# A change to a kernel

A Trainium2 kernel in Tile. Each change is traced through the code before it is run; then its result is given, and at the end why.

## The inputs

From the reference program:

~~~python
D_MODEL = 1024
BATCH = 1
SEQ = 512
DEPTH = 1
DEC_BATCH = 8
DEC_SEQ = 1
PAST_LEN = 1024
PAGE_SIZE = 128
N_HEADS = 8
HEAD_DIM = 64
KV_HEADS = 2
GQA_GROUP = N_HEADS // KV_HEADS
D_ATTN = N_HEADS * HEAD_DIM
D_CONV = D_MODEL - D_ATTN
D_KV = KV_HEADS * HEAD_DIM
CMP_BLOCK = 32
CMP_STRIDE = 16
CMP_RATIO = CMP_BLOCK // CMP_STRIDE
CMP_HIDDEN = HEAD_DIM
SLC_BLOCK = 64
SLC_TOPN = 16
N_LOCAL_BLOCKS = 2
WINDOW = 512
FORCED_SCORE = 1e4
CONV_WIDTH = 31
N_EXPERT_GROUPS = 4
EXPERTS_PER_GROUP = 8
N_EXPERTS = N_EXPERT_GROUPS * EXPERTS_PER_GROUP
D_EXPERT = 256
MOE_TOPK = 2
Q_BLOCK = 128
EPS = 1e-6
NEG_INF = -1e30
D_IN = D_ATTN + 6 * D_KV + 3 * N_HEADS + 2 * D_CONV
kernel_name = 'hymba_nsa_conformer_hmoe_step'
~~~

The reference program's inputs, by name, type and shape:

~~~text
x_prompt: float32 [1, 512, 1024]
x_sample: float32 [8, 1, 1024]
cache_cmp_kv: float32 [1, 80, 128, 2, 2, 64]
cache_slc_kv: float32 [1, 80, 128, 2, 2, 64]
state_win_kv: float32 [1, 8, 512, 2, 2, 64]
state_conv: float32 [1, 8, 30, 512]
page_table: int32 [8, 8]
c_prompt: float32 [1, 1024]
c_sample: float32 [8, 1024]
norm1_g: float32 [1, 1024]
w_ada: float32 [1, 1024, 6144]
b_ada: float32 [1, 6144]
w_in: float32 [1, 1024, 2328]
w_cmp1: float32 [1, 2, 32, 64, 64]
pos_cmp: float32 [1, 2, 32, 64]
w_cmp2: float32 [1, 2, 64, 64]
w_dw: float32 [1, 31, 512]
b_dw: float32 [1, 512]
conv_ln_g: float32 [1, 512]
conv_ln_b: float32 [1, 512]
g_attn_out: float32 [1, 512]
g_conv_out: float32 [1, 512]
w_out: float32 [1, 1024, 1024]
norm2_g: float32 [1, 1024]
w_group: float32 [1, 1024, 4]
b_group: float32 [1, 4]
w_router: float32 [1, 1024, 32]
b_router: float32 [1, 32]
w_gate: float32 [1, 32, 1024, 256]
w_up: float32 [1, 32, 1024, 256]
w_down: float32 [1, 32, 256, 1024]
final_g: float32 [1024]
~~~

## The kernel

This version passes the check below. Parts that the changes do not touch are left out, as marked.

~~~python
from contextlib import ExitStack
import ml_dtypes
import numpy as np
import concourse.bass as bass
import concourse.tile as tile
from concourse import mybir
F32 = mybir.dt.float32
BF16 = mybir.dt.bfloat16
F32R = mybir.dt.float32r
I32 = mybir.dt.int32
AF = mybir.ActivationFunctionType
ALU = mybir.AluOpType
# ... lines 13 to 17 left out
SEQ, D, NB, DH, NE, DE = 512, 1024, 8, 64, 32, 256
NT = SEQ + NB
# ... lines 20 to 28 left out
PLAN = ",c0,spread gn im sel,,,c1,k0 n cp,,,mc,,sn n3 n1 n0 n2,k1 rw,,,nq,,,,,,,,,,,,,cs,"
# ... lines 30 to 47 left out
def _consts():
# ... lines 49 to 72 left out
    for k, v in c.items():
        if v is None:
# ... lines 75 to 103 left out
def layout(x):
# ... lines 105 to 120 left out
    wd = x["w_dw"][0].reshape(31, 4, 128).transpose(2, 0, 1).reshape(128, 124)
    col = lambda v: v.reshape(4, 128).T
    gat = x["g_attn_out"].reshape(2, 4, 64).transpose(0, 2, 1).reshape(128, 4)
    vec = np.concatenate([wd] + [col(x[k]) for k in ("b_dw", "conv_ln_g", "conv_ln_b", "g_conv_out")] + [gat], 1)
# ... lines 125 to 160 left out
def body(tc, I, O, dbg=lambda *a: None):
    nc = tc.nc
    es = ExitStack()
    def pool(name, bufs=1, **kw):
        return es.enter_context(tc.tile_pool(name=name, bufs=bufs, **kw))
    V, S, G, PE, SP = nc.vector, nc.scalar, nc.gpsimd, nc.tensor, nc.sync
# ... lines 167 to 186 left out
    def evac(out, in_, scale=None, eng=None):
        if eng is None:
            eng = "VS"[turn[0] % 2]
            turn[0] += 1
        if eng == "S":
            mark["S"] = S.activation(out, in_, AF.Copy, scale=1.0 if scale is None else scale)
        elif scale is None:
# ... lines 194 to 207 left out
    CI = cp.tile([128, _EARLY], F32, name="CI")
# ... lines 209 to 225 left out
    ident, sel = CI[:, 0:128], CI[:, 128:256]
# ... lines 227 to 230 left out
    def load_raw(kind, pr, hs=(0, 1)):
# ... lines 232 to 240 left out
    def early(what, k):
# ... lines 242 to 260 left out
        else:
            mark["G"] = G.dma_start(CA[:, :nca], I["consts"][:, _EARLY:])
            with tc.issue_after(mark["G"].ins):
# ... lines 264 to 296 left out
    class Comp:
# ... lines 298 to 300 left out
        def flip(self, h, sp, R):
# ... lines 302 to 304 left out
            for c in range(2):
                p = tps("cT", (128, 4, n))
                for j in range(4):
                    s8, k = 2 * sp + j // 2, j % 2
                    PE.transpose(p[:, j, :], R[b:b + n, c, k, 2 * s8:2 * s8 + 2, :], ident[b:b + n, b:b + n])
# ... lines 310 to 356 left out
    hTp = [[page(f"h{nm}{j}", PW)[:, :4 * NT].rearrange("p (c t) -> p c t", c=4).bitcast(F32R) for j in range(2)] for nm in "TL"]
    hT = [[hTp[s][c // 4][:, c % 4] for c in range(8)] for s in range(2)]
    jx = page("jx")[:, 0:1024]
    def norm_x(i):
        with tc.issue_after(mark["S"].ins):
# ... lines 362 to 378 left out
    def load_in(nm, src, n, eng):
        t = wiraw.get(nm)
        if t is None:
# ... lines 382 to 398 left out
    for j in range(len(units) + 2):
# ... lines 400 to 417 left out
        if j == 3:
            with tc.issue_after(mark["V"].ins), tc.issue_after(mark["S"].ins):
# ... lines 420 to 425 left out
        for c in range(8):
            if AS[c] == j:
                with tc.issue_after(mark["PE"].ins):
# ... lines 429 to 443 left out
    def input_tile(i):
        for hh in range(2):
            p = tps("xT")
            for j in range(4):
                c = 4 * hh + j
                PE.transpose(p[:, 128 * j:128 * j + 128], xns[i][:, 128 * c:128 * c + 128], ident)
            full = mid("hx")
            for j in range(4):
                c = 4 * hh + j
                o, s_ = full[:, 128 * j:128 * j + 128], p[:, 128 * j:128 * j + 128]
                if j < JV:
                    V.tensor_scalar(o, s_, AT[:, c, 8:9], BT[:, c, 8:9], op0=ALU.mult, op1=ALU.add)
                else:
                    S.activation(o, s_, AF.Identity, scale=AT[:, c, 8:9], bias=BT[:, c, 8:9])
            split_h(full.rearrange("p (c t) -> p c t", c=4), hh, 128 * i, 128 * i + 128)
# ... lines 459 to 466 left out
    u2 = page("u2", PW)[:, :4 * NT].rearrange("p (b t) -> p b t", b=4)
    y = page("y", PW)[:, :4 * NT].rearrange("p (b t) -> p b t", b=4)
# ... lines 469 to 471 left out
    with tc.issue_after(mark["V"].ins):
# ... lines 473 to 480 left out
    def gated(blk):
# ... lines 482 to 484 left out
        for w in (1, 0):
            for c in range(8):
                for h, (a, b) in enumerate(halves):
# ... lines 488 to 490 left out
        for h, (a, b) in enumerate(halves):
# ... lines 492 to 497 left out
    def conv(blk):
# ... lines 499 to 502 left out
        for k in range(29, -1, -1):
            s_ = 30 - k
            V.scalar_tensor_tensor(yb[:, s_:CVS], ub[:, :CVS - s_], w(k), yb[:, s_:CVS], op0=ALU.mult, op1=ALU.add)
            if CVS < 512:
                t = e2.tile([128, 512 - CVS], F32, name="cvt", tag="cvt", bufs=4)
                S.activation(t, ub[:, CVS - s_:512 - s_], AF.Copy, scale=w(k))
                G.tensor_tensor(yb[:, CVS:512], yb[:, CVS:512], t, op=ALU.add)
    def load_state():
        with tc.issue_after(mark["SP"].ins):
# ... lines 512 to 516 left out
    def state_part():
# ... lines 518 to 521 left out
        with tc.issue_after(mark["SP"].ins):
# ... lines 523 to 526 left out
    def conv_new():
        pu = tps("put", (38, 512))
        for blk in range(4):
            PE.transpose(pu[:, 128 * blk:128 * blk + 128], u2[:, blk, 482:520], ident)
# ... lines 531 to 535 left out
    def fold(sq, eng, out=None):
        eng.tensor_tensor(sq[:, 0:2], sq[:, 0:2], sq[:, 2:4], op=ALU.add)
        out = sq[:, 0] if out is None else out
# ... lines 539 to 542 left out
        PE.matmul(p, sq, one, start=True, stop=True)
# ... lines 544 to 551 left out
    def centre():
        for h, (a, b) in enumerate(halves):
# ... lines 554 to 568 left out
    def normed():
        prb = acc("prb")
        for i in range(4):
            PE.matmul(prb[:, 128 * i:128 * i + 128], rv_[:, i:i + 1].to_broadcast([128, 128]), ident, start=True, stop=True)
        prs = tps("prs", (128, 8))
        PE.matmul(prs, rv_[:8, 4:5].to_broadcast([8, 128]), ident[:8, :8], start=True, stop=True)
# ... lines 575 to 667 left out
    for j, o in enumerate((6, 7)):
# ... lines 669 to 681 left out
    qT = page("qT", PW)[:, :4 * NT].rearrange("p (g t) -> p g t", g=4)
# ... lines 683 to 687 left out
    for g in range(4):
        pq = [acc("pq0"), acc("pq1")]
        for c in range(8):
            for h, (a, b) in enumerate(halves):
# ... lines 692 to 694 left out
        for h, (a, b) in enumerate(halves):
# ... lines 696 to 707 left out
        if g == CN:
            with tc.issue_after(op.ins):
# ... lines 710 to 713 left out
    for pr in range(4):
# ... lines 715 to 730 left out
    def softmax(P, gcol):
# ... lines 732 to 735 left out
        if gcol is None:
# ... lines 737 to 741 left out
        for pr in range(4):
# ... lines 743 to 764 left out
    def gates_new():
        pkn = tps("pkn", (128, 128))
        PE.transpose(pkn, kvs[:, 0:128], ident)
# ... lines 768 to 776 left out
        for pr in range(4):
# ... lines 778 to 780 left out
    def mix_compressed():
        V.tensor_scalar(Pc, Pc, gs[:, 0:1], None, op0=ALU.mult)
        pcT = tps("pcT", (128, 128))
        PE.transpose(pcT, Pc, ident)
        PcT = mid("PcT", 128)
        evac(PcT, pcT)
        for pr in range(4):
# ... lines 788 to 813 left out
    def keys_turned(br):
        p = tps("kTp")
        for i in range(4):
            PE.transpose(p[:, 128 * i:128 * i + 128], kv12[:, br, i, 0:128], ident)
# ... lines 818 to 821 left out
    def scores(kind, n, mask, noff):
# ... lines 823 to 830 left out
        for sb in range(n // 4):
            pS = acc("pS")
            for pr in range(4):
                pT = tps("pT")
                for j in range(4):
                    PE.transpose(pT[:, 128 * j:128 * j + 128], row(kind, pr, 4 * sb + j)[:, 0].rearrange("p k d -> p (k d)"), ident)
                kT = mid("kT")
                evac(kT, pT, None, kte.pop(0))
# ... lines 839 to 852 left out
    def mix(kind, P, n):
        for sb in range(n // 4):
            pT = tps("pT")
            for j in range(4):
                o = 512 * sb + 128 * j
                PE.transpose(pT[:, 128 * j:128 * j + 128], P[:, o:o + 128], ident)
            PT = mid("PT").rearrange("p (a b) -> p a b", a=4)
            evac(PT.rearrange("p a b -> p (a b)"), pT)
# ... lines 861 to 864 left out
    T = dict(spread=spread, im=block_scores, sel=selection, gn=gates_new, sn=scores_new, mc=mix_compressed, c0=lambda: chunks(0),
             c1=lambda: chunks(1), rw=router_weights, cp=compressed_prompt, k0=lambda: keys_turned(0), k1=lambda: keys_turned(1),
             n=normed, n0=lambda: normed_block(0), n1=lambda: normed_block(1), n2=lambda: normed_block(2), n3=lambda: normed_block(3),
             nq=normed_square, cs=conv_stats)
# ... lines 869 to 888 left out
    PE.transpose(pnT, Pn, ident)
    PnT = mid("PnT", 128)
    evac(PnT, pnT)
    for pr in range(4):
        PE.matmul(po[32 * pr:32 * pr + 32, :], PnT[:, 32 * pr:32 * pr + 32], kvs[:, 128:256], start=False, stop=True)
    nw = O[8][0].rearrange("b (n s) c k d -> b n s (c k d)", s=8)
    for pr in range(4):
# ... lines 896 to 902 left out
    PE.transpose(poT, osb, ident)
# ... lines 904 to 929 left out
    with tc.issue_after(mark["V"].ins):
        V.tensor_copy(idb, ident)
# ... lines 932 to 934 left out
    hrow = dr.tile([NT, 1024], F32, name="hrow")
    xrow = dr.tile([SEQ, 1024], F32, name="xrow")
    yrow = dr.tile([4 * NT, 512], F32, name="yrow")
# ... lines 938 to 940 left out
    with tc.issue_after(mark["V"].ins):
# ... lines 942 to 974 left out
    for br in range(2):
        for k, (r, r_) in enumerate(ends):
            S.activation(KS[r, k, br], KF[r, br], AF.Copy)
            S.activation(KS[r_, k, br], KF[r, br], AF.Copy)
        for k, (r, r_) in enumerate(ends):
            V.tensor_tensor(KL[r, br], KF[r, br], KS[r, k, br], op=ALU.subtract)
    def split_q(i):
        t = slice(128 * i, 128 * i + 128)
        for k, (r, r_) in enumerate(ends):
# ... lines 984 to 1013 left out
    def first(out, x, n, m, s_):
# ... lines 1015 to 1017 left out
        V.tensor_reduce(s_, t, axis=AX.X, op=ALU.max)
        if out is not None:
            V.tensor_scalar(out, t, s_, None, op0=ALU.is_equal)
    def choose(i):
# ... lines 1022 to 1040 left out
        before = order[:order.index(i)]
        for n, a in enumerate(before):
# ... lines 1043 to 1088 left out
    def project(i, n):
# ... lines 1090 to 1099 left out
        for j in range(4):
            PE.transpose(p[:, 128 * j:128 * j + 128], xh[:, 128 * j:128 * j + 128], ident)
        xT = mid("x1T")
        evac(xT, p, eng="S")
        yield
        plg[i] = tps("plg", (128, 36))
        for c in range(4):
            PE.matmul(plg[i], xT[:, 128 * c:128 * c + 128], wA[:, 4 * n + c, :], start=(c == 0), stop=(c == 3))
# ... lines 1108 to 1146 left out
    def fill(n=None):
        if n is None:
# ... lines 1149 to 1153 left out
    for i in range(4):
# ... lines 1155 to 1177 left out
        for br in (1, 2):
# ... lines 1179 to 1209 left out
            for kt in range(i + 1):
                PT = []
                for k in range(2):
                    pT = tps("pTp")
                    for g in range(4):
                        PE.transpose(pT[:, 128 * g:128 * g + 128], P[k][:, g, 128 * kt:128 * kt + 128], ident)
                    PT.append(mid("PTp"))
                    evac(PT[k], pT, None, "VS"[k])
# ... lines 1218 to 1242 left out
        for k in range(2):
            pT = tps("pTc", (32, 4, 128))
            for g in range(4):
                PE.transpose(pT[:, g, :], Pc[:, k, g, :], ident)
            PT = mid("PTc")
            evac(PT[:32].rearrange("p (g t) -> p g t", g=4), pT)
# ... lines 1249 to 1265 left out
    for n, i in enumerate(order):
        PE.matmul(pct, Cb[:, i, :], onb[:, 0:1], start=(n == 0), stop=(n == 4))
    for n, i in enumerate(order):
# ... lines 1269 to 1285 left out
    with tc.issue_after(mark["V"].ins):
# ... lines 1287 to 1296 left out
    with tc.issue_after(mark["V"].ins):
# ... lines 1298 to 1322 left out
    for s_ in range(2):
        gi = V.tensor_scalar(gix[64 * s_:64 * s_ + 64], ge[64 * s_:64 * s_ + 64, :, s_], BIG, None, op0=ALU.add)
    rest = ExitStack()
    rest.enter_context(tc.issue_after(gi.ins))
    pe = eb[0:32, 0]
    V.tensor_tensor(pe, pos[0:32], ident[0:32, 0:32], op=ALU.mult)
    V.tensor_reduce(t8[0:32, 0, 0:1], pe, axis=AX.X, op=ALU.add)
    V.tensor_scalar(pe[:, :NE - NF], K("eio")[0:32, NF:32], t8[0:32, 0, 0:1], None, op0=ALU.is_equal)
    pex = tps("pex", (1, NE - NF))
    PE.matmul(pex, K("pio")[0:32], pe[:, :NE - NF], start=True, stop=True)
    exi = cp.tile([1, NE - NF], I32, name="exi")
    V.tensor_copy(exi, pex)
    for a in range(5):
        PE.matmul(pb[:, 1, :], Rs[:, a, 1], BO[:, 0, 2 * a + 1], start=(a == 0), stop=(a == 4))
    t6 = box(NBLK)
    V.tensor_scalar(t6, pb[:, 1], 2.0, K("half"), op0=ALU.mult, op1=ALU.add)
    V.scalar_tensor_tensor(six, pb[:, 0], 4.0, t6, op0=ALU.mult, op1=ALU.add)
    fl = cp.tile([128, 2, NBLK], F32, name="fl")
    V.tensor_scalar(fl[:, 0], pb[:, 0], SEQ - BIG, None, op0=ALU.is_lt)
    V.tensor_scalar(fl[:, 1], pb[:, 0], SEQ - BIG, None, op0=ALU.is_ge)
    V.tensor_tensor(lg[:, :, 0:4], lg[:, :, 0:4], sm[:, 0].unsqueeze(2).to_broadcast([128, 5, 4]), op=ALU.subtract)
    S.activation(lg[:, :, 0:4], lg[:, :, 0:4], AF.Exp)
    V.tensor_reduce(sm[:, 3], lg[:, :, 0:4], axis=AX.X, op=ALU.add)
    V.tensor_tensor(sm[:, 4], sm[:, 2], sm[:, 1], op=ALU.subtract)
    S.activation(sm[:, 4], sm[:, 4], AF.Exp)
    V.scalar_tensor_tensor(sm[:, 5], sm[:, 4], 1.0, sm[:, 3], op0=ALU.add, op1=ALU.mult)
    w2 = rk[:, 0].rearrange("p (i j) -> p i j", j=2)
    V.reciprocal(w2[:, :, 0], sm[:, 5])
    V.tensor_tensor(w2[:, :, 1], w2[:, :, 0], sm[:, 4], op=ALU.mult)
    for f in range(3):
        h_ = box(10, half_=True)
        V.tensor_copy(h_, rk[:, 0])
        if f < 2:
            V.tensor_tensor(rk[:, 0], rk[:, 0], h_, op=ALU.subtract)
        F = BO[:, 1 + f] if f < 2 else small("F2", 5 * NBLK).bitcast(BF16).rearrange("p (a b) -> p a b", a=10)
        V.tensor_tensor(F, BO[:, 0], h_.unsqueeze(2).to_broadcast([128, 10, NBLK]), op=ALU.mult)
        for a in range(10):
            lastw = PE.matmul(pb[:, 2, :], Rs[:, a // 2, a % 2], F[:, a], start=(f == 0 and a == 0), stop=(f == 2 and a == 9))
    V.tensor_copy(wtb, pb[:, 2])
    xe = small("xe", MAXX * 16).bitcast(BF16).rearrange("p (a b) -> p a b", b=32)
    xr = small("xr", 2 * MAXX).rearrange("p (a b) -> p a b", a=2)
    xi = K("blk")[:, :MAXX]
    V.tensor_scalar(ov, ov, -1.0, None, op0=ALU.mult)
    V.tensor_tensor(xe, ov[:, 0:32].unsqueeze(1).to_broadcast([128, MAXX, 32]), xi.unsqueeze(2).to_broadcast([128, MAXX, 32]), op=ALU.is_le)
    V.tensor_reduce(xr[:, 0], xe, axis=AX.X, op=ALU.add)
    V.tensor_scalar(xr[:, 1], xi, ov[:, 32:33], 64.0, op0=ALU.is_ge, op1=ALU.mult)
    V.scalar_tensor_tensor(xr[:, 0], xr[:, 0], -1.0, xr[:, 1], op0=ALU.add, op1=ALU.add)
    xix = cp.tile([128, MAXX], I32, name="xix")
    V.tensor_scalar(xix, xr[:, 0], 128.0, K("pio"), op0=ALU.mult, op1=ALU.add)
    nxi = cp.tile([1, 1], I32, name="nxi")
    V.tensor_copy(nxi, ov[0:1, 32:33])
    rest.close()
    dbg("gix", gix)
    dbg("six", six)
    dbg("wtb", wtb)
    xg, xTs = [A2b, B2b], h2b
    m5h, mt = (cp.tile([128, 512], F32, name=nm, tag=tg) for nm, tg in (("m5h", "c3"), ("mt", "c4")))
    for h in range(2):
        SP.dma_start(m5h[64 * h:64 * h + 64], mrow[3:4, 512 * h:512 * h + 512].to_broadcast([64, 512]))
    def at(W):
        g, u, d = W
        return g.rearrange("p (c f) -> p c f", c=8), u.rearrange("p (c f) -> p c f", c=8), d.rearrange("p (c n) -> p c n", c=2)
    def weights(j):
        if j < NF:
            return at(ahead[j])
        e = nc.values_load(exi[0:1, j - NF:j - NF + 1], engines=[mybir.EngineType.SP], min_val=0, max_val=NE - 1,
                           skip_runtime_bounds_check_because="the positions are a permutation of the experts")
        W = [page(f"eg{j}"), page(f"eu{j}"), page(f"ed{j}")]
        for t, nm in zip(W, ("WG", "WU", "WD")):
            SP.dma_start(t, I[nm][bass.ds(e * 128, 128)])
        return at(W)
    def left(x):
        W = spare[x % len(spare)]
        for t, nm in zip(W, ("WG", "WU", "WD")):
            G.indirect_dma_start(out=t, out_offset=None, in_=I[nm],
                                 in_offset=bass.IndirectOffsetOnAxis(ap=xix[:, x:x + 1], axis=0), bounds_check=NE * 128 - 1, oob_is_err=False)
        return at(W)
    def gather(pr):
        G.indirect_dma_start(out=xg[pr % 2], out_offset=None, in_=hrow[:, :],
                             in_offset=bass.IndirectOffsetOnAxis(ap=gix[:, pr:pr + 1], axis=0), bounds_check=NT - 1, oob_is_err=False)
    def turned(pr, hh):
        if hh == 0 and pr + 1 not in asked:
            gather(pr + 1)
        x = xg[pr % 2]
        xT = xTs[pr % 2].rearrange("p (c t) -> p c t", c=8)
        p = tps("xTp")
        for j in range(4):
            c = 4 * hh + j
            with tc.issue_after(lastw.ins) if pr == 0 else ExitStack():
                PE.transpose(p[:, 128 * j:128 * j + 128], x[:, 128 * c:128 * c + 128], ident)
        evac(xT[:, 4 * hh:4 * hh + 4].rearrange("p a b -> p (a b)"), p)
    def up(b, W, cs):
        s_ = b % 2
        xT = xTs[b // 2 % 2].rearrange("p (c t) -> p c t", c=8)
        if b not in pgus:
            pgus[b] = acc("pgu", (128, 256))
        for c in cs:
            for h, w in enumerate(W[:2]):
                PE.matmul(pgus[b][64 * h:64 * h + 64, :], xT[:, c, 64 * s_:64 * s_ + 64], w[:, c, :], start=(c == 0), stop=(c == 7))
    def hidden(b):
        pgu = pgus.pop(b)
        hd = hds[b] = small("hd")
        S.activation(hd[64:128], pgu[0:64], AF.Silu)
        V.tensor_tensor(hd[64:128], pgu[64:128], hd[64:128], op=ALU.mult)
    def flip(b):
        hd = hds.pop(b)
        pT = tps("hTp", (128, 2, 64))
        for c in range(2):
            PE.transpose(pT[:, c, :], hd[64:128, 128 * c:128 * c + 128], ident[64:128, 64:128])
        hTs_[b] = small("hTe", 128).rearrange("p (c t) -> p c t", c=2)
        evac(hTs_[b], pT, eng="V")
    def down(b, wd):
        hT_ = hTs_.pop(b)
        pd = acc("pd")
        for c in range(2):
            for h in range(2):
                PE.matmul(pd[64 * h:64 * h + 64, :], hT_[:, c, :], wd[:, c, 512 * h:512 * h + 512], start=(c == 0), stop=(c == 1))
        ot = mid("ot")
# ... lines 1441 to 1447 stand in the diff
    def run(blocks, asks):
        before = None
        for n, (b, W) in enumerate(blocks):
            W = W()
            if n == 0:
                turned(b // 2, 0)
                turned(b // 2, 1)
            up(b, W, range(0, UP))
            if before:
                flip(before[0])
            up(b, W, range(UP, 8))
            if b % 2 and n + 1 < len(blocks):
                turned(b // 2 + 1, 0)
            hidden(b)
            if before:
                down(*before)
            if b % 2 and n + 1 < len(blocks):
                turned(b // 2 + 1, 1)
            before = b, W[2]
        flip(before[0])
        down(*before)
    pgus, hds, hTs_, scat = {}, {}, {}, []
    asked = {0, OV0 // 2, NBLK // 2}
    gather(0)
    fetch(3 * NF - sum(PRE) - sum(FI))
    todo = []
    for j in range(NE):
        hold = {}
        for _ in range(2 if NF <= j < NF + HV else 1):
            todo.append((len(todo), lambda j=j, hold=hold: hold.setdefault(0, hold.get(0) or weights(j))))
    run(todo, asked)
    gfq = cp.tile([128, 256], F32, name="gfq", tag="c1")
    with tc.issue_after(mark["S"].ins):
        S.dma_start(gfq, I["GFQ"])
    gfb = page("gf")[:, 0:1024]
    SP.dma_start(gfb, I["GF"])
    xt = [page("xt0"), page("xt1")]
    for i in range(4):
        SP.dma_start(half(xt[i // 2], i % 2), xrow[128 * i:128 * i + 128])
    spare = [[page(f"sg{j}"), page(f"su{j}"), page(f"sd{j}")] for j in range(3)]
    nxv = nc.values_load(nxi[0:1, 0:1])
    with tc.If(nxv > 0):
        gather(OV0 // 2)
        run([(b, lambda b=b: left(b - OV0)) for b in range(OV0, NBLK)], asked)
    ry = yrow.rearrange("(t a) f -> t (a f)", a=4)
    ssf = cp.tile([128, 8], F32, name="ssf")
    rsf = cp.tile([128, 8], F32, name="rsf")
    ysq = mid("ysq").rearrange("p (a f) -> p a f", a=2)
    V.memset(ysq, 0.0)
    yt = [page(f"yt{i}") for i in range(4)]
    for i in range(4):
        for j in range(2):
            SP.dma_start(half(yt[i], j), ry[128 * i:128 * i + 128, 1024 * j:1024 * j + 1024])
        if i == 1:
            for q in range(4):
                SP.dma_start(ysq[32 * q:32 * q + 8].rearrange("p a (c j) -> p (a c) j", c=8),
                             ry[512:520].rearrange("b (x r j) -> b x r j", r=4, j=32)[:, :, q])
    fs = small("fs")
    def total(i):
        t, t1, x = half(yt[i], 0), half(yt[i], 1), half(xt[i // 2], i % 2)
        (G if i in GT else V).tensor_tensor(x, x, t, op=ALU.add)
        n = 1024 // TH[i]
        for h in range(TH[i]):
            c = slice(n * h, n * h + n)
            op = V.tensor_tensor(t[:, c], x[:, c], t1[:, c], op=ALU.add)
            S.activation(t1[:, c], t[:, c], AF.Square, scale=1.0 / 32, accum_out=ssf[:, 2 * i + h:2 * i + h + 1])
        r = rsf[:, i:i + 1]
        if TH[i] == 2:
            V.scalar_tensor_tensor(r, ssf[:, 2 * i:2 * i + 1], EPS, ssf[:, 2 * i + 1:2 * i + 2], op0=ALU.add, op1=ALU.add)
        else:
            V.tensor_scalar(r, ssf[:, 2 * i:2 * i + 1], EPS, None, op0=ALU.add)
        G.tensor_tensor(r, r, mh[:, 0:1], op=ALU.pow)
        return op
    def final(i):
        n = 1024 // TF[i]
        for h in range(TF[i]):
            c = slice(n * h, n * h + n)
            t = half(yt[i], 0)[:, c]
            if i in GF_:
                S.activation(t, t, AF.Copy, scale=rsf[:, i:i + 1])
                G.tensor_tensor(t, t, gfb[:, c], op=ALU.mult)
            else:
                V.scalar_tensor_tensor(t, t, rsf[:, i:i + 1], gfb[:, c], op0=ALU.mult, op1=ALU.mult)
            SP.dma_start(O[0][0, 128 * i:128 * i + 128, c], t)
    def sample():
        G.tensor_tensor(fs, ysq[:, 0], ysq[:, 1], op=ALU.add)
        G.tensor_tensor(fs, fs, m5s, op=ALU.mult)
        G.tensor_tensor(fs, fs, x1s, op=ALU.add)
    op = None
    for nm in ORD.split():
        with tc.issue_after(op.ins) if op is not None and nm[0] in ISS else ExitStack():
            r = (sample() if nm == "s" else quarter_rstd(rsf[:, 4:5], fs, 1.0 / D, EPS) if nm == "q" else
                 total(int(nm[1])) if nm[0] == "t" else final(int(nm[1])))
        if nm[0] == "t":
            op = r
    V.scalar_tensor_tensor(fs, fs, rsf[:, 4:5], gfq, op0=ALU.mult, op1=ALU.mult)
    oq = O[1].rearrange("b t (c r j) -> (b t) c r j", r=4, j=32)
    for q in range(4):
        S.dma_start(oq[:, :, q], fs[32 * q:32 * q + 8].rearrange("p (c j) -> p c j", c=8))
    es.close()
_OUTS = [(1, 512, 1024), (8, 1, 1024), (1, 1, 512, 2, 2, 64), (1, 1, 512, 2, 2, 64), (1, 1, 512, 2, 2, 64),
         (1, 1, 30, 512), (1, 8, 1, 2, 2, 64), (1, 8, 1, 2, 2, 64), (1, 8, 512, 2, 2, 64), (1, 8, 30, 512)]
def kernel(**inputs):
    import concourse.bacc as _bacc
    from concourse.bass_utils import run_bass_kernel_spmd as _run
    nc = _bacc.Bacc("TRN2", target_bir_lowering=False, num_devices=1)
    arrays, ins, outs = {}, {}, []
    for name, a in layout(inputs).items():
        arrays[f"in_{name}"] = a
        ins[name] = nc.dram_tensor(f"in_{name}", a.shape, mybir.dt.from_np(a.dtype), kind="ExternalInput").ap()
    for i, shape in enumerate(_OUTS):
        outs.append(nc.dram_tensor(f"out_{i}", shape, F32, kind="ExternalOutput").ap())
    with tile.TileContext(nc) as tc:
        body(tc, ins, outs)
    r = _run(nc, [arrays], core_ids=[0])
    return tuple(r.results[0][f"out_{i}"] for i in range(len(_OUTS)))
~~~

## The check

Each version is built for the chip and then run in the instruction-level simulator with its race detector on. The run must end, and the outputs must be finite and agree with the reference within bounds. A version can fail by a data race, a semaphore race, a deadlock, NaN or inf, wrong values, a read of memory that it has not written, or a refusal by the build. The simulator fills memory that was never written with NaN and refuses most reads of bytes that still belong to an earlier tile. Tile gives a tile its slot at its first write; tiles of one tag take their slots in the order in which the code first writes them, while other ready work may be reordered; a deadlock over slots is found when the kernel is built. The race detector takes semaphore waits and drains, with what follows from them, as order. Queue order serves between TensorE's matmuls and transposes, except in the row-tile case below; on another engine it does not order a compute instruction's write after an earlier compute instruction's read, whatever the distance. It also counts as data races, when nothing orders them, two engines on one PSUM bank and 32-partition quadrant, reads included; two matmuls from different row tiles of one tiling mode into one bank and quadrant; and two Pool instructions in which different Q7 cores both read or both write the same 16 partitions, the cores being counted from each operand's start partition. A wait on an engine's compute instruction covers its earlier compute instructions. Most reads of SBUF or PSUM bytes last written under another tensor's name are refused, padding included.

## Change 1, to the kernel above

~~~diff
--- before.py
+++ after.py
@@ -1441,7 +1441,7 @@
         V.tensor_scalar(mt, m5h, fl[:, 0, b:b + 1], fl[:, 1, b:b + 1], op0=ALU.mult, op1=ALU.add)
         V.scalar_tensor_tensor(ot, pd, wtb[:, b:b + 1], mt, op0=ALU.mult, op1=ALU.mult)
         st = G.indirect_dma_start(out=yrow[:, :], out_offset=bass.IndirectOffsetOnAxis(ap=six[:, b:b + 1], axis=0), in_=ot, in_offset=None,
-                                  bounds_check=4 * NT - 1, oob_is_err=False)
+                                  bounds_check=4 * NT - 1, oob_is_err=False, compute_op=ALU.add)
         for o in scat:
             tc.declare_no_dep(st.ins, o.ins, reason="rows of other slots")
         scat.append(st)
~~~

### Trace

1. The diff has one hunk, in `down`. The scatter `st = G.indirect_dma_start(out=yrow[:, :], ..., in_=ot, ...)` gains `compute_op=ALU.add`. Source `ot` ([128, 512], F32), index column `six[:, b:b + 1]`, bound `4 * NT - 1` = 2079 and destination `yrow` are as before. No PSUM bank, pool tag, shape or slot count changes. The new access is a read of the addressed `yrow` rows in DRAM.

2. Is the operation legal on this queue? The Trainium skill's DMA page ties per-element accumulate during DMA to SWDGE, issued from GpSimd, and `G` is `nc.gpsimd`. `ot` is read as the operand of a `V.scalar_tensor_tensor` output from `mid`, and `yrow` is declared `dr.tile([4 * NT, 512], F32, name="yrow")`. Both sides hold 512 columns per row, and the loads out of `yrow` go by plain `SP.dma_start`, which cannot cast. No cast or shape fault is visible here.

3. Which rows does each scatter name? `ry = yrow.rearrange("(t a) f -> t (a f)", a=4)` makes four rows per token: two slots times two halves of 512. `six` is formed as `4.0 * pb[:, 0] + t6`, with `t6 = 2.0 * pb[:, 1] + K("half")`: four times the token term, plus twice the slot, plus the half. A token t thus owns rows 4t to 4t+3; token 0 owns 0..3, token 260 owns 1040..1043, token 519 owns 2076..2079.

4. How many writes does one row get? There are NT = 520 tokens with two chosen experts, so 1040 assignments; each gives two halves, 2080 rows, equal to `4 * NT`. A block carries 64 slots: `pd[64 * h:64 * h + 64, :]` for h = 0, 1 fills partitions 0..63 and 64..127. Every row is therefore meant to be written exactly once, and empty slots fall outside the bound and are dropped through `oob_is_err=False`. The add thus has no earlier partial sum to join; in the old code the plain write gave the final contents.

5. Do the accumulates race? `for o in scat: tc.declare_no_dep(st.ins, o.ins, reason="rows of other slots")` removes the direct dependencies between scatters. The skill warns that an accumulate reads its destination and writes later, and that another write landing between is lost; it also warns about repeated indices inside one DMA. By step 4, rows are distinct inside one scatter and between scatters. The first block's rows and the last block's rows do not meet, so the new read of a row collides with no other scatter's write. That suspicion closes on row disjointness.

6. Who writes `yrow` before the first scatter? The printed lines with its name are the `dr.tile` call, the scatter, and `ry`, whose loads come after all blocks. No printed memset or DMA fills `yrow` with zero. `V.memset(ysq, 0.0)` clears an SBUF tile, not this DRAM tile. Lines 938 to 940 and others are left out; nothing printed shows a zero fill, and the overwriting scatter of step 4 needed none.

7. First trip, b = 0: the scatter takes up to 128 rows of `yrow`, reads what they hold, adds `ot`, and writes back. The tile has never been written, and the simulator fills such memory with NaN. NaN + `ot` is NaN in every in-range element. A middle block and the last one meet the same state, because their rows are fresh too.

8. Does the NaN reach an output? `SP.dma_start(half(yt[i], j), ry[...])` loads token rows; `total` executes `tensor_tensor(x, x, t, op=ALU.add)` with t from `yt`, then squares into `ssf`; `final` multiplies and stores to `O[0]`. For the sample rows, `ysq` passes through `sample` to `O[1]`. Nothing selects or masks on the way to either output.

9. Could the failure appear as a refused read instead? The refusal of bytes still owned by an earlier tile or last written under another name does not fit: `yrow` is its own named DRAM tile, and no printed line shows earlier use of those bytes. The stated behaviour for bytes never written is the NaN fill, so here NaN is likely to come first.

10. Weighing: engine legality and row races close; the missing initial contents hold on every schedule. The forecast is NaN from the first accumulating scatter, with a refused read of unwritten memory the lesser alternative, and a pass only if an unprinted line clears `yrow`.

Verdict before the run: it produces NaN or inf (chance of passing: 6 in 100).

### Result

The version produced NaN or inf.

~~~text
NonfiniteError: yrow_2895 has 131072 nan elements, 100%
~~~

## Trying a fix

Step 7 found it: `yrow` has no contents before the first accumulating scatter. The 131072 elements of `yrow_2895` equal 128 x 1024, the size of one load `ry[128 * i:128 * i + 128, 1024 * j:1024 * j + 1024]`; 100% means every row of it was a sum onto NaN.

~~~diff
--- before.py
+++ after.py
@@ -1469,4 +1469,9 @@
     pgus, hds, hTs_, scat = {}, {}, {}, []
     asked = {0, OV0 // 2, NBLK // 2}
+    zero = mid("yz")
+    V.memset(zero, 0.0)
+    for r0 in range(0, 4 * NT, 128):
+        nr = min(128, 4 * NT - r0)
+        SP.dma_start(yrow[r0:r0 + nr], zero[:nr])
     gather(0)
     fetch(3 * NF - sum(PRE) - sum(FI))
~~~

Sixteen stores of 128 rows and one of 32 zero all 2080 rows, so each sum is 0 plus `ot`. The scatter on `yrow[:, :]` must wait for the stores; later scatters follow that wait on the Pool queue. The zeros borrow one `mid` slot, as `ysq` does, so no pool grows. The risk left is the unordered accumulates: their new reads may count as races if they are judged by the whole tensor instead of by rows. Chance of passing: 77 in 100.

The patched version passed the check.

The run confirms that zeroed rows cure the fault with `compute_op=ALU.add` kept, and that the scatters' new reads raise no race in the check; it was not run on a chip. That `mid("yz")` takes a slot without growing a pool rests on the left-out definition of `mid`.

## Why change 1 failed

The deciding rule is the check's NaN fill for memory never written, joined with the Trainium skill's DMA page, which has an accumulate read its destination. Before the change the scatter overwrote its rows, so their old contents never entered the result.

A chip would be harmed too: that page has the initial value kept in the sum, so whatever `yrow` held would be added to the result; its size there was not run.

The trace in hindsight. The forecast was right, by the real cause. Steps 6 and 7 decided it: no printed initial write to `yrow`, and an add that reads it.

Steps 3 to 5 take the token rows, the dropped empty slots and the disjointness partly from left-out lines (how `pb` and `K("half")` are filled). The patched version passed with the direct dependencies between the accumulates removed, which agrees with step 5. The patched version passed with the accumulates unordered among themselves, which agrees with step 5. Step 6's doubt about an unprinted zero fill is settled: 100% NaN rules one out for the reported elements. Step 9's alternative of a refused read is settled for the first failure. The count points to a final load as the place of report, though the message names no instruction, while the NaN arises at the scatters as step 7 says.

To carry over. When an overwriting scatter becomes an accumulating one, find, for every row that it adds into, a write that initialises the row and is ordered before the first accumulate into it; disjoint rows do not replace it.
